# A change to a kernel

A Trainium2 kernel in Tile. Each change is traced through the code before it is run; then its result is given, and at the end why.

## The inputs

From the reference program:

~~~python
D_MODEL = 1024
BATCH = 1
SEQ = 1024
DEPTH = 1
GRID_W = 64
Q_BLOCK = 128
ROPE_THETA = 10000.0
EPS = 1e-6
MLA_HEADS = 8
MLA_NOPE_DIM = 64
MLA_ROPE_DIM = 32
MLA_V_DIM = 64
Q_LORA_RANK = 256
KV_LORA_RANK = 128
GQA_HEADS = 8
GQA_KV_HEADS = 2
GQA_HEAD_DIM = 64
IN_COLS = (Q_LORA_RANK, KV_LORA_RANK, MLA_ROPE_DIM,
           GQA_HEADS * GQA_HEAD_DIM, GQA_KV_HEADS * GQA_HEAD_DIM, GQA_KV_HEADS * GQA_HEAD_DIM)
D_IN = sum(IN_COLS)
MLA_OUT = MLA_HEADS * MLA_V_DIM
GQA_OUT = GQA_HEADS * GQA_HEAD_DIM
D_MIX = MLA_OUT + GQA_OUT
D_FF = 2816
N_MOD = 9
kernel_name = "hybrid_mla_gqa_macaron_adaln_encoder"
_drawn_inputs = setup_inputs
def setup_inputs(seed: int = 0) -> dict:
    key = jax.random.key(seed)
    ks = jax.random.split(key, 24)
    D, L = D_MODEL, DEPTH
    def w(k, shape, fan_in, mult=1.0):
        return jax.random.normal(k, shape, jnp.float32) * (fan_in ** -0.5) * mult
    def gain(k, shape):
        return 1.0 + 0.02 * jax.random.normal(k, shape, jnp.float32)
    return {
        "x": jax.random.normal(ks[0], (BATCH, SEQ, D), jnp.float32),
        "c": jax.random.normal(ks[1], (BATCH, D), jnp.float32),
        "w_ada": w(ks[2], (L, D, N_MOD * D), D, 0.5),
        "b_ada": 0.02 * jax.random.normal(ks[3], (L, N_MOD * D), jnp.float32),
        "g_ffn1": gain(ks[4], (L, D)),
        "w1_gu": w(ks[5], (L, D, 2 * D_FF), D),
        "w1_down": w(ks[6], (L, D_FF, D), D_FF),
        "g_mix": gain(ks[7], (L, D)),
        "w_in": w(ks[8], (L, D, D_IN), D),
        "g_q_lat": gain(ks[9], (L, Q_LORA_RANK)),
        "w_uq": w(ks[10], (L, Q_LORA_RANK, MLA_HEADS * (MLA_NOPE_DIM + MLA_ROPE_DIM)), Q_LORA_RANK),
        "g_kv_lat": gain(ks[11], (L, KV_LORA_RANK)),
        "w_ukv": w(ks[12], (L, KV_LORA_RANK, MLA_HEADS * (MLA_NOPE_DIM + MLA_V_DIM)), KV_LORA_RANK),
        "g_qhead": gain(ks[13], (L, GQA_HEAD_DIM)),
        "g_khead": gain(ks[14], (L, GQA_HEAD_DIM)),
        "g_out_mla": gain(ks[15], (L, MLA_OUT)),
        "g_out_gqa": gain(ks[16], (L, GQA_OUT)),
        "w_out": w(ks[17], (L, D_MIX, D), D_MIX),
        "g_ffn2": gain(ks[18], (L, D)),
        "w2_gu": w(ks[19], (L, D, 2 * D_FF), D),
        "w2_down": w(ks[20], (L, D_FF, D), D_FF),
        "g_final": gain(ks[21], (D,)),
    }
def setup_inputs(seed=0):
    import zlib
    import numpy as np
    out = dict(_drawn_inputs(seed))
    spreads = {}
    factors = {'g_ffn1': 8.0,
     'g_mix': 8.0,
     'g_q_lat': 8.0,
     'g_kv_lat': 8.0,
     'g_qhead': 8.0,
     'g_khead': 8.0,
     'g_out_mla': 64.0,
     'g_out_gqa': 64.0,
     'g_ffn2': 22.379,
     'g_final': 7.561}
    for name, (base, spread) in spreads.items():
        noise = np.random.default_rng([zlib.crc32(name.encode()), seed]).standard_normal(out[name].shape)
        drawn = base * np.exp(spread * noise) if base else spread * noise
        out[name] = __import__('jax').numpy.asarray(drawn.astype(out[name].dtype))
    for name, factor in factors.items():
        out[name] = (out[name] * factor).astype(out[name].dtype)
    return out
~~~

## The kernel

This version passes the check below. Parts that the changes do not touch are left out, as marked.

~~~python
from contextlib import ExitStack
import numpy as np
import concourse.bass as bass
import concourse.tile as tile
from concourse import mybir
from concourse.masks import make_identity
from concourse._compat import with_exitstack
F32 = mybir.dt.float32
BF16 = mybir.dt.bfloat16
F32R = mybir.dt.float32r
AF = mybir.ActivationFunctionType
ALU = mybir.AluOpType
# ... lines 13 to 15 left out
P = 128
D = 1024
S = 1024
KT = D // P
NT = S // P
FF = 2816
NF = FF // P
H = 8
EPS = 1e-6
RING = 9
# ... lines 26 to 32 stand in the diff
    return ap.bitcast(F32)
class Stream:
    def __init__(self, nc, rawp, ring):
        self.nc, self.ring = nc, ring
        self.raw_pools = {"raw": (lambda: rawp.tile([P, 2048], F32, tag="raw", name="raw"), RAWB)}
        self.raw_live = {}
        self.specs, self.where = [], {}
        self.n_dma = self.i = self.j = 0
        self.live = self.freed = 0
        self.hold = self.hold_step = 10 ** 6
        self.raws, self.units = {}, {}
    def add(self, src, steps, raw="raw"):
        for st in steps:
            if isinstance(st, tuple):
                self.where[st[0]] = len(self.specs)
        self.specs.append((src, steps, raw))
    def _dma_ahead(self):
        while self.n_dma < min(self.hold, len(self.specs)):
            srcs, _, kind = self.specs[self.n_dma]
# ... lines 52 to 54 left out
            alloc, bufs = self.raw_pools[kind]
            if self.raw_live.get(kind, 0) + need > bufs:
                return
            for src in srcs if many else [srcs]:
                if isinstance(src, tuple):
                    self.nc.sync.dma_start(src[0](), src[1])
                    continue
                raw = alloc()
                n = 1
                for d in src.shape[1:]:
                    n *= d
                dst = raw[:, 0:n]
                if len(src.shape) == 3:
                    dst = dst.rearrange("p (a b) -> p a b", a=src.shape[1])
                self.nc.sync.dma_start(dst, src)
                raws.append(raw[:, 0:n])
# ... lines 71 to 73 left out
    def split(self, key, ap):
        nc, n = self.nc, ap.shape[1]
        hi = self.ring.tile([P, 512], F32R, tag="uh", name="uh")
        lo = self.ring.tile([P, 512], F32R, tag="ul", name="ul")
        nc.scalar.copy(hi[:, 0:n], ap)
        nc.vector.tensor_tensor(lo[:, 0:n], ap, f32(hi[:, 0:n]), op=ALU.subtract)
        self.units[key] = (hi, lo)
        self.live += 1
    def _step(self):
        self._dma_ahead()
        src, steps, kind = self.specs[self.i]
        assert self.n_dma > self.i
        raw = self.raws[self.i]
        st = steps[self.j]
        if isinstance(st, tuple):
            key, sl, fn = st
            self.split(key, fn(raw) if fn else raw[:, sl])
        else:
            st(raw)
        self.j += 1
        if self.j == len(steps):
            self.raw_live[kind] -= len(raw) if isinstance(src, list) else 1
# ... lines 96 to 100 left out
    def pump(self, n=2):
        while n and self.i < min(self.hold_step, len(self.specs)):
            if self._next_is_block() and self.live >= RING:
                break
            self._step()
            n -= 1
        self.live -= self.freed
        self.freed = 0
# ... lines 109 to 117 left out
    def upto(self, i):
        while self.i < i:
            assert not (self._next_is_block() and self.live >= RING)
            self._step()
# ... lines 122 to 125 left out
class Background:
    def __init__(self):
        self.gens = []
    def spawn(self, gen):
        self.gens.append(gen)
        return gen
    def step(self):
        for g in list(self.gens):
            if next(g, self) is self:
                self.gens.remove(g)
    def finish(self, *which):
        while any(g in self.gens for g in which) if which else self.gens:
            self.step()
@with_exitstack
def encoder_layer(ctx: ExitStack, tc: tile.TileContext, a: dict, out: bass.AP):
    nc = tc.nc
    const = ctx.enter_context(tc.tile_pool(name="const", bufs=1))
    ring = ctx.enter_context(tc.tile_pool(name="ring", bufs=RING))
    rawp = ctx.enter_context(tc.tile_pool(name="rawp", bufs=RAWB))
    tmp = ctx.enter_context(tc.tile_pool(name="tmp", bufs=6))
    sm = ctx.enter_context(tc.tile_pool(name="sm", bufs=4))
    sp = ctx.enter_context(tc.tile_pool(name="sp", bufs=4))
    dram = ctx.enter_context(tc.tile_pool(name="dram", bufs=1, space=DRAM))
    st = Stream(nc, rawp, ring)
    st.raw_pools["graw"] = (lambda: t2("graw"), 2)
    bg = Background()
    def tick(n=2):
        bg.step()
        st.pump(n)
        ada_ticks[0] += 1
        if ada_ticks[0] % 2 == 0:
            ada.pump(1)
    t4pool = {}
    def t4(name, dt=F32):
        pool, bufs = t4pool["p"]
        return pool.tile([P, 1024], dt, tag="t4", name=name, bufs=bufs)
# ... lines 162 to 169 left out
    def inv_rms(ss, dims, r):
        v = small(ss.shape[1], "v")
        if isinstance(dims, int):
            nc.vector.tensor_scalar(v, ss, 1.0 / dims, EPS, op0=ALU.mult, op1=ALU.add)
        else:
            for i, d in enumerate(dims):
                nc.vector.tensor_scalar(v[:, i:i + 1], ss[:, i:i + 1], 1.0 / d, EPS, op0=ALU.mult, op1=ALU.add)
# ... lines 177 to 180 left out
    ones = const.tile([P, P], F32, name="ones")
    nc.vector.memset(ones, 1.0)
# ... lines 183 to 186 left out
    cact = const.tile([P, KT], F32, name="cact")
    xd = dram.tile([S, D], F32, name="xd")
    xd2 = dram.tile([S, D], F32, name="xd2")
    g_d = {nm: dram.tile([P, NF // 2, 512], F32, name=f"g_{nm}") for nm in ("A11", "A12", "A22", "S1", "S2", "S3", "S4")}
    ge_d = dram.tile([NE // 2, P, 512], F32, name="ge_d")
# ... lines 192 to 197 left out
    kg_d = dram.tile([2, P, S], F32, name="kg_d")
    v_d = dram.tile([H, P, NT, P], F32, name="v_d")
    vg_d = dram.tile([2, P, NT, P], F32, name="vg_d")
    modA = [const.tile([P, KT], F32, name=f"modA{i}") for i in range(3)]
    modB = [const.tile([P, KT], F32, name=f"modB{i}") for i in range(3)]
    p0p = ctx.enter_context(tc.tile_pool(name="p0", bufs=3, space=PSUM))
    p2p = ctx.enter_context(tc.tile_pool(name="p2", bufs=2, space=PSUM))
    p1p = ctx.enter_context(tc.tile_pool(name="p1", bufs=1, space=PSUM))
    SIX = ("0", "0", "0", "1", "2 low", "2 low")
    ALL_BANKS, PAIRS, SINGLES = ("0", "0", "0", "1", "2", "2"), ("2", "2"), ("0",)
    banks = {}
    def use_banks(kinds):
        banks.update(kinds=kinds, n=0, pair=None)
    def ps2():
        return p2p.tile([P, 1024], F32, tag="ps2", name="ps2")
    def ps1():
        if banks["pair"] is not None:
            p = banks["pair"][:, 512:1024]
            banks["pair"] = None
            return p
        kind = banks["kinds"][banks["n"] % len(banks["kinds"])]
        banks["n"] += 1
        if kind[0] == "2":
            p = ps2()
            if kind == "2":
                banks["pair"] = p
            return p[:, 0:512]
        return (p0p if kind == "0" else p1p).tile([P, 512], F32, tag="ps1", name="ps1")
    use_banks(ALL_BANKS)
# ... lines 227 to 230 left out
    def ada_use(blk, kt):
        def use(raw):
            if kt == 0:
                if accs:
                    bg.finish()
                accs[blk] = t4("acc")
                nc.gpsimd.memset(accs[blk], 0.0)
                nc.sync.dma_start(accs[blk][0:1, :], a["b_ada"][blk:blk + 1, :])
            acc = accs[blk]
            nc.vector.scalar_tensor_tensor(out=acc, in0=raw, scalar=cact[:, kt:kt + 1], in1=acc,
                                           op0=ALU.mult, op1=ALU.add)
            if kt == KT - 1:
                bg.spawn(ada_done[blk]())
        return use
    for blk in (2, 4, 3, 5, 7, 6, 8):
        for kt in range(KT):
            ada.add(a["w_ada"][kt * P:(kt + 1) * P, blk * D:(blk + 1) * D], [ada_use(blk, kt)])
    def mod_cols(blk, i, gcol=None):
        yield
        acc = accs.pop(blk)
        p = ps1()
        for m in range(KT):
            nc.tensor.matmul(p[:, m:m + 1], acc[:, m * P:(m + 1) * P], ones[:, 0:1], start=True, stop=True)
        yield
        if gcol is None:
            nc.vector.tensor_copy(modB[i], p[:, 0:KT])
        else:
            nc.vector.scalar_tensor_tensor(out=modA[i], in0=p[:, 0:KT], scalar=1.0,
                                           in1=cols[:, gcol:gcol + KT], op0=ALU.add, op1=ALU.mult)
    def mod_gate(blk, scale, dst):
        yield
        acc = accs.pop(blk)
        for n in range(2):
            ns = slice(n * 512, (n + 1) * 512)
            p = ps1()
            nc.tensor.matmul(p, ones, acc[:, ns], start=True, stop=True)
# ... lines 267 to 275 left out
    def norm_gen(t, xt, i, hTh=None, hTl=None, hf=None):
        ss = small(1, "ss")
        sumsq(xt, ss)
        yield
        r = small(1, "r")
        inv_rms(ss, D, r)
        yield
        xn = t4("xn")
        nc.vector.tensor_scalar(xn, xt, r, None, op0=ALU.mult)
        yield
        c, q = divmod(t, 4)
        qs = slice(q * P, (q + 1) * P)
        p = [ps1().rearrange("p (k q) -> p k q", k=4) for half in range(2)]
        for k in range(KT):
            nc.tensor.transpose(out=p[k // 4][:, k % 4, :], in_=xn[:, k * P:(k + 1) * P], identity=ident)
        h = hf[c][:, :, qs] if hf else t4("h").rearrange("p (k q) -> p k q", k=KT)
        for k in range(KT):
            nc.scalar.activation(h[:, k, :], p[k // 4][:, k % 4, :], AF.Identity,
                                 scale=modA[i][:, k:k + 1], bias=modB[i][:, k:k + 1])
        if hf:
            return
        yield
# ... lines 298 to 300 left out
        nc.vector.tensor_tensor(dl, h, f32(dh), op=ALU.subtract)
    def alloc_hT(pool):
        hTh = [pool.tile([P, KT, 512], F32R, tag=f"hTh{c}", name=f"hTh{c}") for c in range(2)]
        hTl = [pool.tile([P, KT, 512], F32R, tag=f"hTl{c}", name=f"hTl{c}") for c in range(2)]
        return hTh, hTl
    def gated_add(x, p, gate):
        y = t2("gy")[:, 0:x.shape[1]]
        nc.vector.tensor_tensor(y, p, gate, op=ALU.mult)
        nc.vector.tensor_tensor(x, x, y, op=ALU.add)
    def bcast_row(pool, src, name):
        r = pool.tile([P, src.shape[0]], F32, name=name, bufs=1)
# ... lines 312 to 322 stand in the diff
                tmps[nm] = sp.tile([P, 512], F32, tag="S", name="S")
                get = lambda v: tmps[v] if isinstance(v, str) else raw[:, A[v]]
                eng.tensor_tensor(tmps[nm], get(x), get(y), op=op)
            return f
        def blk(nm, v):
            if isinstance(v, str):
                return ((i, u, nm), None, lambda raw: tmps[v])
            return ((i, u, nm), A[v], None)
        direct = not early
        steps = [comb("S1", nc.gpsimd, 2, 3, ALU.add), comb("S3", nc.gpsimd, 0, 2, ALU.subtract)]
        if direct:
            steps.append(blk("A11", 0))
        steps += [comb("S2", nc.vector, "S1", 0, ALU.subtract), blk("S2", "S2")]
        if direct:
            steps.append(blk("A12", 1))
        steps += [blk("S1", "S1"), blk("S3", "S3"), comb("S4", nc.vector, 1, "S2", ALU.subtract), blk("S4", "S4"),
                  blk("A22", 3)]
        return [(src, steps)]
    gtp = {}
    class GateUp:
        def __init__(self, i):
            self.i, self.Bh, self.Bl = i, {}, {}
            self.c1, self.s, self.bank, self.g = {}, {}, {}, {}
        def alloc(self, pool, names):
            for k2 in range(2):
                for nm in names:
                    h = pool.tile([P, 2, 512], F32R, name=f"{nm}h{k2}")
                    l = pool.tile([P, 2, 512], F32R, name=f"{nm}l{k2}")
                    for e in range(2):
                        self.Bh[nm, 2 * k2 + e] = h[:, e, :]
                        self.Bl[nm, 2 * k2 + e] = l[:, e, :]
# ... lines 354 to 370 stand in the diff
                ks = slice(kk * P, (kk + 1) * P)
                f, l = start and kk == 0, stop and kk == 3
                bh, bl = self.Bh[bn, kk], self.Bl[bn, kk]
                nc.tensor.matmul(p, wh[:, ks], bh, start=f, stop=False, skip_group_check=True)
                nc.tensor.matmul(p, wh[:, ks], bl, start=False, stop=False, skip_group_check=True)
                nc.tensor.matmul(p, wl[:, ks], bh, start=False, stop=l, skip_group_check=True)
            if kks[-1] == 3:
                st.release((self.i, u, wn))
        def keep_p1(self, u):
            self.c1[u] = t2("c1")
            nc.scalar.copy(self.c1[u], self.bank[u])
        def post(self, u, i, c, p, add=None):
            fp, ab = divmod(u, 2)
            if ab == 0:
                s = self.s[fp, i, c] = gtp["s"]()
                if add is not None:
                    nc.vector.tensor_tensor(s, p, add, op=ALU.add)
                nc.scalar.activation(s, p if add is None else s, AF.Silu)
            else:
                s = self.s.pop((fp, i, c))
                g = gtp["g"]()
                if add is not None:
                    nc.vector.tensor_tensor(g, p, add, op=ALU.add)
                nc.vector.tensor_tensor(g, p if add is None else g, s, op=ALU.mult)
                self.g[G_NAME[i, c]] = g
                self.g_out(fp, G_NAME[i, c])
        def g_out(self, fp, nm):
            g = self.g
            def put(nm):
                (nc.sync if nm[0] == "A" else nc.gpsimd).dma_start(g_d[nm][:, fp, :], g[nm])
# ... lines 401 to 404 left out
            if nm != "A21":
                put(nm)
            if nm == "A11":
                comb("S3", "A11", "A21", ALU.subtract)
            if nm == "A22":
                comb("S1", "A21", "A22", ALU.add, "A21")
                comb("S2", "S1", "A11", ALU.subtract, "A11")
                comb("S4", "A12", "S2", ALU.subtract, "A12")
        def early(self, prepare):
# ... lines 414 to 421 stand in the diff
                    for u in (u0, u0 + 1):
                        nm = ("A11", "B11") if qq < 2 else ("A12", "B21")
                        k0 = 2 * (qq % 2)
                        self.prod(self.bank[u], u, *nm, (k0, k0 + 1), qq < 2, True)
                        if qq == 1:
                            self.keep_p1(u)
                    bg.step()
                    st.pump(1)
            for u in range(NE):
                self.post(u, 0, 0, self.bank[u])
# ... lines 432 to 437 stand in the diff
            for u in range(NU):
                early = u < NE
                if early and u % 2:
                    self.g["A21"] = gtp["g"]()
                    nc.sync.dma_start(self.g["A21"], ge_d[u // 2])
                if not early:
                    self.bank[u] = ps1()
                    self.prod(self.bank[u], u, "A11", "B11", K4, True, True)
                    self.keep_p1(u)
                    tick()
                c1 = self.c1.pop(u)
                b = ps1()
                self.prod(b, u, "S2", "T2", K4, True, True)
                u2 = t2("U2")
                nc.vector.tensor_tensor(u2, b, c1, op=ALU.add)
                tick()
                if not early:
                    self.prod(self.bank[u], u, "A12", "B21", K4, False, True)
                    self.post(u, 0, 0, self.bank[u])
                    tick()
                self.prod(b, u, "S1", "T1", K4, False, True)
                u4 = t2("U4")
                nc.vector.tensor_tensor(u4, b, c1, op=ALU.add)
                tick()
                c = ps1()
                self.prod(c, u, "S3", "T3", K4, True, True)
                self.post(u, 1, 1, c, u4)
                tick()
                self.prod(b, u, "S4", "B22", K4, False, True)
                self.post(u, 0, 1, b, c1)
                tick()
                self.prod(c, u, "A22", "T4", K4, False, True)
                self.post(u, 1, 0, c, u2)
                del self.bank[u]
                tick()
    def gu_specs(i):
        for u in range(NU):
            for src, steps in unit_specs(i, u, "rest" if u < NE else None):
                st.add(src, steps)
    KP = NF // 2
    CH = ((0, 4), (4, 8), (8, KP))
    DOWN = (("A11", "B11"), ("A12", "B21"), ("S2", "T2"), ("S3", "T3"), ("S1", "T1"), ("A22", "T4"), ("S4", "B22"))
# ... lines 480 to 483 left out
    def down_specs(i):
        for j, (an, bn) in enumerate(DOWN):
            for n, (k0, k1) in enumerate(CH):
# ... lines 487 to 493 left out
                steps = []
                for k in range(k0, k1):
                    sl = slice((k - k0) * 512, (k - k0 + 1) * 512)
                    def add(o, x, y, eng, op=ALU.subtract, k=k):
                        def f(raw):
                            at = lambda q: wq_at(q, k, k + 1)
                            if o is None:
                                wq["t"] = sp.tile([P, 512], F32, tag="S", name="S")
                            eng.tensor_tensor(wq["t"] if o is None else at(o), at(x), at(y), op=op)
                        return f
# ... lines 504 to 507 left out
                    if bn == "T1":
                        steps.append(add(None, 3, 0, nc.vector))
                    steps.append(((i, an, k), None, lambda raw, sl=sl: raw[0][:, sl]))
                    if bn == "T1":
                        steps.append(((i, bn, k), None, lambda raw: wq["t"]))
                    else:
                        q = {"B11": 0, "T2": 0, "T3": 1, "B21": 2, "T4": 2, "B22": 3}[bn]
                        steps.append(((i, bn, k), None, lambda raw, q=q, k=k: wq_at(q, k, k + 1)))
                st.add(srcs, steps)
# ... lines 517 to 522 left out
    def down(i, x, gate, finish, before=None):
        acc = {}
        def mms(s, tt, j, k, start, stop):
# ... lines 526 to 528 left out
            tsl = slice(tt * P, (tt + 1) * P)
            p = acc[s][tt]
            nc.tensor.matmul(p, gh[:, tsl], wh, start=start, stop=False, skip_group_check=True)
            nc.tensor.matmul(p, gh[:, tsl], wl, start=False, stop=False, skip_group_check=True)
            nc.tensor.matmul(p, gl[:, tsl], wh, start=False, stop=stop, skip_group_check=True)
        def drain(p, c, half, last):
            for tt in range(4):
                if tt:
                    yield
                t = 4 * c + tt
                ns = slice(half * 512, (half + 1) * 512)
                gated_add(x[t][:, ns], p[tt], gate[:, ns])
                if last:
                    finish(t)
        for j, (c, half) in enumerate(((1, 0), (1, 0), (0, 0), (0, 1), (0, 1), (0, 0), (1, 1))):
            s = j % 2
            if j == 0:
                use_banks(ALL_BANKS)
                acc[0] = [ps1() for tt in range(4)]
                acc[1] = [ps1() for tt in range(4)]
            if j == 6:
                use_banks(PAIRS)
# ... lines 551 to 554 left out
            for k in range(nk):
                for tt in range(4):
                    mms(s, tt, j, k, start and k == 0, k == KP - 1)
                st.release((i, DOWN[j][0], k), (i, DOWN[j][1], k))
                tick(6)
            if j < 6:
                bg.spawn(drain(acc[s], c, half, j == 5))
        for tt in range(4):
            for k in range(nk, KP):
                mms(0, tt, 6, k, False, k == KP - 1)
            t = 4 + tt
            gated_add(x[t][:, 512:1024], acc[0][tt], gate[:, 512:1024])
            finish(t)
            if tt == 3:
                use_banks(ALL_BANKS)
                for k in range(nk, KP):
                    st.release((i, DOWN[6][0], k), (i, DOWN[6][1], k))
            tick(6)
# ... lines 573 to 596 stand in the diff
    down_specs(1)
    def units(nm, r, n):
        per = 512 // n
        tot = a[r].shape[1] // n
        st.add(a[r], [((nm, k // per), slice(k * n, min(k + per, tot) * n), None) for k in range(0, tot, per)])
    units("b", "w_in_b", 256)
    for j in range(2):
        st.add(a["w_in_c"][j], [(("c", 4 * j + k), slice(k * 512, (k + 1) * 512), None) for k in range(4)])
    for j in range(2):
        st.add(a["w_in_a"][j], [(("a", 4 * j + k), slice(k * 416, (k + 1) * 416), None) for k in range(4)])
    st.add(a["w_uq_p"], [(("up", 0), slice(0, 512), None)])
    st.add(a["w_uk_uq"], [((nm, k), slice(o, o + 512), None)
                          for nm, k, o in (("uk", 0, 0), ("un", 0, 1024), ("un", 1, 1536), ("uk", 1, 512))])
    hold_o = len(st.specs)
    for c in range(2):
# ... lines 612 to 620 stand in the diff
    down_specs(2)
    T_NAMES = ("B22", "T1", "T2", "T3", "T4")
    G_NAME = {(0, 0): "A21", (1, 0): "A22", (0, 1): "A11", (1, 1): "A12"}
    def gu_pools(es):
        gp = es.enter_context(tc.tile_pool(name="gp", bufs=1))
# ... lines 626 to 629 left out
    rs = ExitStack()
    R1 = rs.enter_context(tc.tile_pool(name="R1", bufs=1, side="right"))
    ffn = GateUp(1)
    ffn.alloc(R1, ("B11", "B21"))
    ss_ = ExitStack()
    hs_ = ExitStack()
# ... lines 636 to 642 stand in the diff
        for t in ts:
            nc.sync.dma_start(x[t], a["x"][t * P:(t + 1) * P, :])
    def start_gen(t):
        ss = small(1, "ss")
        sumsq(x[t], ss)
        yield
        r = small(1, "r")
        inv_rms(ss, D, r)
        yield
        xn = t4("xn")
        nc.vector.tensor_scalar(xn, x[t], r, None, op0=ALU.mult)
        yield
        c, q = divmod(t, 4)
        for half in range(2):
            p = ps1().rearrange("p (k q) -> p k q", k=4)
# ... lines 658 to 660 left out
            nc.scalar.copy(hf[c][:, half * 4:half * 4 + 4, q * P:(q + 1) * P], p)
    rows = t2("rows")[0:NROW, 0:P]
    nc.scalar.dma_start(rows, a["rows"])
    x_loads(range(4))
    pc = ps1()
    nc.tensor.transpose(out=pc[:, 0:NROW], in_=rows, identity=ident[0:NROW, 0:NROW])
# ... lines 667 to 705 stand in the diff
        nc.vector.tensor_copy(modB[0][:, ks], p[:, 0:2])
        nc.vector.scalar_tensor_tensor(out=modA[0][:, ks], in0=p[:, 2:4], scalar=1.0,
                                       in1=cols[:, C_GF1 + 2 * q:C_GF1 + 2 * q + 2], op0=ALU.add, op1=ALU.mult)
        for k in (2 * q, 2 * q + 1):
            modulate(0, k)
            ffn.split_b("B11" if k < 4 else "B21", k % 4, hf[0][:, k, :], nc.vector)
        if q == 2:
            bg.finish()
            ss_.close()
            R2.append(rs.enter_context(tc.tile_pool(name="R2", bufs=1, side="right")))
            ffn.alloc(R2[0], T_NAMES)
            st.hold, st.hold_step = hold_u0 + 1, hold_u0
        if q >= 2:
# ... lines 719 to 725 stand in the diff
    hs_.close()
    gs = ExitStack()
    gup = gu_pools(gs)
    ada.raw_pools["raw"] = (lambda: gup.tile([P, D], F32, tag="ada", name="ada", bufs=2), 2)
    ada.hold = ada.hold_step = 10 ** 6
    st.hold, st.hold_step = hold_d1 + 2, hold_d1
    ffn.run()
    while ada.i < len(ada.specs):
        ada.pump(1)
    bg.finish()
    gs.close()
    rs.close()
    ds_ = ExitStack()
    dp = ds_.enter_context(tc.tile_pool(name="dp", bufs=1))
    t4pool["p"] = (dp, 4)
    def hT_pools(es, side):
        return [es[c].enter_context(tc.tile_pool(name=f"hT{c}", bufs=2, side=side)) for c in range(2)]
    def hT_tile(hp, dt=F32R):
        return hp.tile([P, KT * 512], dt, tag="hT", name="hT")
    hs = [ExitStack(), ExitStack()]
    hps = hT_pools(hs, "right")
    qs_ = ExitStack()
    qp_ = qs_.enter_context(tc.tile_pool(name="wq", bufs=1, side="right"))
    wq_start(1, lambda c: hT_tile(hps[c], F32), qp_)
    x = [dp.tile([P, D], F32, name=f"x{t}") for t in range(NT)]
    st.hold = st.hold_step = hold_o
# ... lines 752 to 758 left out
    def hT_alloc():
        for l in (hTh, hTl):
            l.append(hT_tile(hps[len(l)]).rearrange("p (k q) -> p k q", k=KT))
    norms = {}
    def finish1(t):
# ... lines 764 to 766 left out
        norms[t] = bg.spawn(norm_gen(t, x[t], 1, hTh, hTl))
    down(1, x, gate, finish1, lambda j: x_load(range(4)) if j == 1 else None)
    qs_.close()
    zs1 = ExitStack()
    zp1 = zs1.enter_context(tc.tile_pool(name="zp1", bufs=1, side="right"))
    VG = zp1.tile([P, 2, NT, P], F32R, name="VG")
    kgraw = zp1.tile([P, NT, P], F32, name="kgraw")
    def in_proj(t, nm, n, last=None):
        c, q = divmod(t, 4)
        qs = slice(q * P, (q + 1) * P)
        p = ps1()
        per = 512 // n
        for k in range(KT):
            uh, ul = st.get((nm, k // per))
            ks = slice((k % per) * n, (k % per + 1) * n)
            mm3(p[:, 0:n], hTh[c][:, k, qs], hTl[c][:, k, qs], uh[:, ks], ul[:, ks], k == 0, k == KT - 1)
# ... lines 783 to 785 left out
    for t in range(NT):
        bg.finish(norms[t])
# ... lines 788 to 807 left out
    for nm, w in (("ct", 64), ("st", 64), ("cp", 32), ("sp", 32)):
# ... lines 809 to 844 left out
        for hf in range(2):
            nc.vector.tensor_tensor(wv[:, :, :, hf, :], sv[:, :, :, 1 - hf, :], tv[:, :, :, hf, :], op=ALU.mult)
        pr = t2("rpr")[:, 0:n * w].rearrange("p (h w) -> p h w", h=n)
        nc.vector.tensor_tensor(pr, src, ctab, op=ALU.mult)
# ... lines 849 to 876 left out
        hi = sp.tile([P, 512], F32R, tag="S", name="sph")
        lo = sp.tile([P, 512], F32R, tag="S", name="spl")
# ... lines 879 to 976 left out
            qp_st[0] = rawp.tile([P, 2048], F32R, tag="raw", name="qp").rearrange("p (s j c) -> p s j c", s=2, j=2)
# ... lines 978 to 984 left out
    def q_pe(t):
# ... lines 986 to 988 left out
        for k in range(2):
            ws = slice(k * 256, (k + 1) * 256)
# ... lines 991 to 997 left out
        vt = rawp.tile([P, 2048], F32R, tag="raw", name="vt")[:, 0:1024].rearrange("p (h e) -> p h e", h=H)
# ... lines 999 to 1045 left out
    def at_pool(name, bufs=1):
        return ats.enter_context(tc.tile_pool(name=name, bufs=bufs, side="right"))
# ... lines 1048 to 1098 left out
        po = p1p.tile([P, 512], F32, tag="ps1", name="po")
# ... lines 1100 to 1105 left out
    def o_out(g):
        gr = groups.pop(g)
        hd = heads[g // 4]
        pr = p1p.tile([P, 512], F32, tag="ps1", name="pr")
# ... lines 1110 to 1116 left out
        nc.vector.tensor_tensor(oall[g % 4 // 2][:, hd.cb, t0:t0 + 2, hd.hcol:hd.hcol + 64], osum,
                                rl.unsqueeze(2).broadcast_to([P, 2, 64]), op=ALU.mult)
    ap_ = at_pool("ap", 2)
    php.append(at_pool("ph0"))
    zs.close()
    kvp.append(at_pool("kv1"))
    php.append(at_pool("ph1"))
    use_banks(SINGLES)
# ... lines 1125 to 1128 left out
    for s in range(NQ + LAG + 3):
# ... lines 1130 to 1135 left out
        if 0 <= b < NQ:
# ... lines 1137 to 1145 left out
            es = slice(e * P, (e + 1) * P)
            pts = []
            for n in range(2):
                pt = ps1().rearrange("p (k q) -> p k q", k=4)
# ... lines 1150 to 1158 left out
        if 0 <= b < NQ:
            for n in range(2):
                nsl = slice(4 * n, 4 * n + 4)
                nc.vector.tensor_tensor(gr.pl[:, nsl, es], pts[n], f32(gr.ph[:, nsl, es]), op=ALU.subtract)
# ... lines 1163 to 1168 left out
        if s % 2 == 0 or s < FS:
            fill_step()
        if s % 2 or s < FS:
            bg.step()
        st.pump(1)
    assert not groups and not fill
    ats.close()
    ls_.close()
    use_banks(SIX)
    ws = ExitStack()
# ... lines 1179 to 1185 stand in the diff
    gout = t4w.tile([P, D], F32, name="gout", bufs=1)
    nc.sync.dma_start(gout, a["g_out"].partition_broadcast(P))
    gout = gout.rearrange("p (j w) -> p j w", j=8)
    def xw_load(t):
        x[t] = xwp.tile([P, D], F32, tag="xw", name="xw")
        nc.sync.dma_start(x[t], xd[t * P:(t + 1) * P, :])
    def o_gen(t):
        c, tt = divmod(t, 4)
        ss = small(2, "sso")
        junk = t2("junko")
        for n in range(2):
            nc.scalar.activation(junk.rearrange("p (j w) -> p j w", j=4), oall[c][:, 4 * n:4 * n + 4, tt, :], AF.Square,
                                 accum_out=ss[:, n:n + 1])
        yield
        r = small(2, "ro")
        inv_rms(ss, 512, r)
        yield
        on = t4("on").rearrange("p (j w) -> p j w", j=8)
        for n in range(2):
            nsl = slice(4 * n, 4 * n + 4)
# ... lines 1206 to 1213 stand in the diff
                nc.tensor.transpose(out=p[:, k, :], in_=on[:, 4 * n + k, :], identity=ident)
            nsl = slice(4 * n, 4 * n + 4)
# ... lines 1216 to 1225 stand in the diff
    for c in range(2):
        for n in range(4):
            nsl = slice(n * 256, (n + 1) * 256)
            for tt in range(4):
                t = 4 * c + tt
                bg.finish(ogens[t])
                p = ps1()
                for k in range(KT):
                    js = slice((k % 2) * 256, (k % 2 + 1) * 256)
                    uh, ul = st.get(("o", c, n, k // 2))
# ... lines 1236 to 1243 stand in the diff
                    if c == 1 and tt == 0:
                        hf[1] = hT_tile(hps[0], F32).rearrange("p (k q) -> p k q", k=KT)
                    nc.sync.dma_start(xd2[t * P:(t + 1) * P, :], x[t])
                    norms[t] = bg.spawn(norm_gen(t, x[t], 2, hf=hf))
                if tt == 3:
                    st.release(*[("o", c, n, j) for j in range(4)])
# ... lines 1250 to 1275 stand in the diff
    st.hold, st.hold_step = hold_d2 + 2, hold_d2
    ffn.run()
    gs.close()
    rs.close()
    fs = ExitStack()
    hps2 = hT_pools([fs, fs], "left")
    wq_start(2, lambda c: hT_tile(hps2[c], F32), fs.enter_context(tc.tile_pool(name="wq3", bufs=1)))
    dp = fs.enter_context(tc.tile_pool(name="dp2", bufs=1))
    t4pool["p"] = (dp, 3)
    x = [dp.tile([P, D], F32, name=f"z{t}") for t in range(NT)]
    st.hold = st.hold_step = 10 ** 6
# ... lines 1287 to 1297 left out
    def final_gen(t):
        ss = small(1, "ss")
        sumsq(x[t], ss)
        yield
        r = small(1, "r")
        inv_rms(ss, D, r)
        yield
        y = t4("yo")
        nc.vector.scalar_tensor_tensor(out=y, in0=x[t], scalar=r, in1=gfin, op0=ALU.mult, op1=ALU.mult)
        nc.sync.dma_start(out[t * P:(t + 1) * P, :], y)
    down(2, x, gate, lambda t: bg.spawn(final_gen(t)), before2)
    bg.finish()
    fs.close()
def _layout(inp):
# ... lines 1312 to 1316 left out
    o["b_ada01"] = b.transpose(1, 0, 2).reshape(4, 512)
    w = g["w_ada"][0].reshape(2, 4, P, 9, D)[:, :, :, 0:2].reshape(2, 4, P, 2, 4, 256)
    o["w_ada01"] = w.transpose(4, 0, 2, 1, 3, 5).reshape(4, 2, P, 2048)
    for k in ("g_qhead", "g_khead", "g_final"):
        o[k] = g[k].reshape(-1)
    for i in "12":
        w = g[f"w{i}_gu"][0].reshape(2, 4, P, 2, NF // 2, 2, P)
        o[f"w{i}_gu"] = w.transpose(4, 3, 2, 5, 0, 1, 6).reshape(NF // 2, 2, P, 2048)
# ... lines 1325 to 1338 left out
    w = g["w_out"][0].reshape(KT, P, 4, 256)
    o["w_out_r"] = w.transpose(2, 1, 0, 3).reshape(4, P, 2048)
    for cn, sn, dim in (("ct", "st", 64), ("cp", "sp", 32)):
# ... lines 1342 to 1348 left out
        for pos in (row, col):
            ang = (pos[:, None] * inv[None, :]).astype(np.float32)
            cc, s_ = np.cos(ang), np.sin(ang)
            cs += [cc, cc]
            sn_ += [-s_, s_]
        for nm, tb in ((cn, cs), (sn, sn_)):
# ... lines 1355 to 1370 left out
~~~

## The check

Each version is built for the chip and then run in the instruction-level simulator with its race detector on. The run must end, and the outputs must be finite and agree with the reference within bounds. A version can fail by a data race, a semaphore race, a deadlock, NaN or inf, wrong values, a read of memory that it has not written, or a refusal by the build. The simulator fills memory that was never written with NaN and refuses most reads of bytes that still belong to an earlier tile. Tile gives a tile its slot at its first write; tiles of one tag take their slots in the order in which the code first writes them, while other ready work may be reordered; a deadlock over slots is found when the kernel is built.

## Change 1, to the kernel above

~~~diff
--- before.py
+++ after.py
@@ -26,7 +26,11 @@
 RAWB = 2
 NE = 4
 TAIL = 3
-FS = 4
+QB = 1
+DIRECT = (3, 7)
+MODP = 1
+BN = 1
+FS = 2
 MLA_SCALE = 96.0 ** -0.5
 GQA_SCALE = 0.125
 def f32(ap):
@@ -312,11 +316,13 @@
         nc.sync.dma_start(r, src.partition_broadcast(P))
         return r
     NU = NF
+    def first_spec(i, fp):
+        src = a[f"w{i}_gu"][fp, :, :, 0:1024].rearrange("e p c -> p e c")
+        return src, [((i, 2 * fp + e, nm), slice(e * 1024 + o, e * 1024 + o + 512), None)
+                     for nm, o in (("A11", 0), ("A12", 512)) for e in range(2)]
     def unit_specs(i, u, early):
         src = a[f"w{i}_gu"][u // 2, u % 2]
         A = [slice(j * 512, (j + 1) * 512) for j in range(4)]
-        if early == "first":
-            return [(src[:, 0:1024], [((i, u, "A11"), A[0], None), ((i, u, "A12"), A[1], None)])]
         tmps = {}
         def comb(nm, eng, x, y, op):
             def f(raw):
@@ -354,17 +360,19 @@
         def split_b(self, nm, kk, src, eng):
             nc.scalar.copy(self.Bh[nm, kk], src)
             eng.tensor_tensor(self.Bl[nm, kk], src, f32(self.Bh[nm, kk]), op=ALU.subtract)
-        def build(self, hf, kk):
+        def build(self, hf, kk, part):
             b11, b21, b12, b22 = hf[0][:, kk, :], hf[0][:, kk + 4, :], hf[1][:, kk, :], hf[1][:, kk + 4, :]
-            nc.gpsimd.tensor_tensor(b11, b12, b11, op=ALU.subtract)
-            self.split_b("B22", kk, b22, nc.vector)
-            nc.gpsimd.tensor_tensor(b12, b22, b12, op=ALU.subtract)
-            nc.vector.tensor_tensor(b22, b22, b11, op=ALU.subtract)
-            self.split_b("T2", kk, b22, nc.vector)
-            self.split_b("T1", kk, b11, nc.vector)
-            nc.vector.tensor_tensor(b21, b21, b22, op=ALU.subtract)
-            self.split_b("T3", kk, b12, nc.vector)
-            self.split_b("T4", kk, b21, nc.gpsimd)
+            if part == 0:
+                nc.gpsimd.tensor_tensor(b11, b12, b11, op=ALU.subtract)
+                self.split_b("T1", kk, b11, nc.vector)
+                nc.vector.tensor_tensor(b11, b22, b11, op=ALU.subtract)
+                self.split_b("T2", kk, b11, nc.vector)
+            else:
+                nc.gpsimd.tensor_tensor(b12, b22, b12, op=ALU.subtract)
+                self.split_b("T3", kk, b12, nc.vector)
+                self.split_b("B22", kk, b22, nc.vector)
+                nc.vector.tensor_tensor(b21, b21, b11, op=ALU.subtract)
+                self.split_b("T4", kk, b21, nc.gpsimd)
         def prod(self, p, u, wn, bn, kks, start, stop):
             wh, wl = st.get((self.i, u, wn))
             for kk in kks:
@@ -414,8 +422,7 @@
             for u in range(NE):
                 self.bank[u] = ps1()
             for q in range(5):
-                if q < 4:
-                    prepare(q)
+                prepare(q)
                 for u0, qq in ((0, q), (2, q - 1)):
                     if not 0 <= qq < 4:
                         continue
@@ -432,6 +439,30 @@
                 self.bank[u] = None
                 if u % 2:
                     nc.sync.dma_start(ge_d[u // 2], self.g["A21"])
+        def early2(self, prepare):
+            K4 = (0, 1, 2, 3)
+            for u in range(NE):
+                self.bank[u] = ps1()
+                self.prod(self.bank[u], u, "A11", "B11", K4, True, True)
+                self.keep_p1(u)
+                st.pump(2)
+                if u == QB:
+                    builds = prepare()
+                if u >= QB:
+                    for k in range(BN):
+                        next(builds, None)
+                bg.step()
+            for u in range(NE):
+                self.prod(self.bank[u], u, "A12", "B21", K4, False, True)
+                self.post(u, 0, 0, self.bank[u])
+                self.bank[u] = None
+                if u % 2:
+                    nc.sync.dma_start(ge_d[u // 2], self.g["A21"])
+                st.pump(2)
+                for k in range(BN):
+                    next(builds, None)
+            for _ in builds:
+                pass
         def run(self):
             use_banks(SIX)
             K4 = (0, 1, 2, 3)
@@ -573,24 +604,23 @@
     acc01 = {}
     def use01(q, kt):
         def use(raw):
-            e = kt % 4
-            src = raw[:, e * 512:(e + 1) * 512]
+            src = raw[:, kt % 4 * 512:(kt % 4 + 1) * 512]
             cc = cact[:, kt:kt + 1]
-            if e == 3:
-                nc.gpsimd.tensor_scalar(acc01[q][2 + kt // 4], src, cc, None, op0=ALU.mult)
-                return
-            ac = acc01[q][e % 2]
-            nc.vector.scalar_tensor_tensor(out=ac, in0=src, scalar=cc, in1=ac, op0=ALU.mult, op1=ALU.add)
+            ac, p = acc01[q]
+            if kt in DIRECT:
+                for m in range(4):
+                    nc.tensor.matmul(p[:, m:m + 1], src[:, m * P:(m + 1) * P], cc, start=kt == DIRECT[0], stop=False,
+                                     skip_group_check=True)
+            else:
+                nc.vector.scalar_tensor_tensor(out=ac, in0=src, scalar=cc, in1=ac, op0=ALU.mult, op1=ALU.add)
         return use
     ends01 = []
     for q in range(4):
         for j in range(2):
-            st.add(a["w_ada01"][q, j], [use01(q, 4 * j + e) for e in range(4)], raw="raw01")
+            st.add(a["w_ada01"][q, j], [use01(q, 4 * j + e) for e in (3, 0, 1, 2)], raw="raw01")
         ends01.append(len(st.specs))
         if q < 2:
-            for u in (2 * q, 2 * q + 1):
-                for src, steps in unit_specs(1, u, "first"):
-                    st.add(src, steps)
+            st.add(*first_spec(1, q))
     hold_u0 = len(st.specs) + 1
     gu_specs(1)
     hold_d1 = len(st.specs)
@@ -612,9 +642,8 @@
         for n in range(4):
             st.add(a["w_out_r"][n], [(("o", c, n, j), slice(j * 512, (j + 1) * 512), None) for j in range(4)])
     hold_f2 = len(st.specs)
-    for u in range(NE):
-        for src, steps in unit_specs(2, u, "first"):
-            st.add(src, steps)
+    for fp in range(NE // 2):
+        st.add(*first_spec(2, fp))
     hold_g2 = len(st.specs)
     gu_specs(2)
     hold_d2 = len(st.specs)
@@ -636,7 +665,7 @@
     hfp = hs_.enter_context(tc.tile_pool(name="hfp", bufs=2))
     hf = [hfp.tile([P, KT, 512], F32, tag="oh", name="hf") for c in range(2)]
     xs = ss_.enter_context(tc.tile_pool(name="xs", bufs=1, side="right"))
-    st.raw_pools["raw01"] = (lambda: xs.tile([P, 2048], F32, tag="raw01", name="raw01", bufs=3), 3)
+    st.raw_pools["raw01"] = (lambda: xs.tile([P, 2048], F32, tag="raw01", name="raw01", bufs=4), 4)
     t4pool["p"] = (xs, 2)
     x = [xs.tile([P, D], F32, name=f"x{t}") for t in range(NT)]
     def x_loads(ts):
@@ -667,39 +696,40 @@
     nc.vector.tensor_copy(cols, pc[:, 0:NROW])
     nc.scalar.activation(cact, cols[:, 0:KT], AF.Silu)
     def acc_new(q):
-        acc01[q] = [xs.tile([P, 512], F32, tag=f"acc{j}", name=f"acc{j}", bufs=2) for j in range(2)]
-        for ac in acc01[q]:
-            nc.gpsimd.memset(ac, 0.0)
-        acc01[q] += [xs.tile([P, 512], F32, tag="pp", name="pp", bufs=4) for j in range(2)]
-        nc.scalar.dma_start(acc01[q][0][0:1, :], a["b_ada01"][q:q + 1, :])
+        ac = xs.tile([P, 512], F32, tag="acc", name="acc", bufs=2)
+        nc.gpsimd.memset(ac, 0.0)
+        nc.scalar.dma_start(ac[0:1, :], a["b_ada01"][q:q + 1, :])
+        acc01[q] = ac, ps1()
     acc_new(0)
     acc_new(1)
     st.hold, st.hold_step = ends01[-1] + 2, ends01[-1]
     st._dma_ahead()
+    x_loads(range(4, 8))
     for t in range(4):
         bg.spawn(start_gen(t))
         bg.step()
     bg.finish()
     def modulate(c, k):
         if c == 1:
-            nc.vector.tensor_scalar(hf[c][:, k, :], hf[c][:, k, :], modA[0][:, k:k + 1], modB[0][:, k:k + 1],
+            (nc.gpsimd if MODP else nc.vector).tensor_scalar(hf[c][:, k, :], hf[c][:, k, :], modA[0][:, k:k + 1], modB[0][:, k:k + 1],
                                     op0=ALU.mult, op1=ALU.add)
             return
         nc.scalar.activation(hf[c][:, k, :], hf[c][:, k, :], AF.Identity,
                              scale=modA[0][:, k:k + 1], bias=modB[0][:, k:k + 1])
     def prepare1(q):
+        if q == 4:
+            for kk in range(4):
+                ffn.build(hf, kk, 1)
+            return
         if q == 2:
             for t in range(4, 8):
                 bg.spawn(start_gen(t))
                 bg.step()
-        st.upto(ends01[q] + (2 if q < 2 else 0))
-        if q == 1:
-            x_loads(range(4, 8))
-        p = ps1()
+        st.upto(ends01[q] + (1 if q < 2 else 0))
+        ac, p = acc01[q]
         for m in range(4):
-            for j, ac in enumerate(acc01[q]):
-                nc.tensor.matmul(p[:, m:m + 1], ac[:, m * P:(m + 1) * P], ones[:, 0:1], start=j == 0,
-                                 stop=j == len(acc01[q]) - 1)
+            nc.tensor.matmul(p[:, m:m + 1], ac[:, m * P:(m + 1) * P], ones[:, 0:1], start=False, stop=True,
+                             skip_group_check=True)
         if q < 2:
             acc_new(q + 2)
         ks = slice(2 * q, 2 * q + 2)
@@ -719,7 +749,7 @@
             for kk in (2 * q - 4, 2 * q - 3):
                 modulate(1, kk)
                 modulate(1, kk + 4)
-                ffn.build(hf, kk)
+                ffn.build(hf, kk, 0)
     R2 = []
     gtp["s"], gtp["g"] = lambda: t2("es"), lambda: t2("eg")
     ffn.early(prepare1)
@@ -1179,7 +1209,9 @@
     wt = ExitStack()
     t4w = wt.enter_context(tc.tile_pool(name="t4w", bufs=3, side="right"))
     t4pool["p"] = (t4w, 3)
-    oTp = ws.enter_context(tc.tile_pool(name="oTp", bufs=6, side="right"))
+    oA = ExitStack()
+    oTpA = oA.enter_context(tc.tile_pool(name="oTpA", bufs=3))
+    oTp = ws.enter_context(tc.tile_pool(name="oTp", bufs=5, side="right"))
     xwp = ws.enter_context(tc.tile_pool(name="xwp", bufs=6, side="right"))
     oT, x, hf = {}, {}, {}
     gate = bcast_row(t4w, gd[1], "gate")
@@ -1206,8 +1238,9 @@
             nc.vector.scalar_tensor_tensor(out=on[:, nsl], in0=oall[c][:, nsl, tt, :], scalar=r[:, n:n + 1],
                                            in1=gout[:, nsl], op0=ALU.mult, op1=ALU.mult)
         yield
-        oh = oTp.tile([P, KT, P], F32R, tag="oth", name="oth")
-        ol = oTp.tile([P, KT, P], F32R, tag="otl", name="otl")
+        pool = oTpA if t < 3 else oTp
+        oh = pool.tile([P, KT, P], F32R, tag="oth", name="oth")
+        ol = pool.tile([P, KT, P], F32R, tag="otl", name="otl")
         for n in range(2):
             p = ps1().rearrange("p (k q) -> p k q", k=4)
             for k in range(4):
@@ -1216,10 +1249,15 @@
             nc.scalar.copy(oh[:, nsl, :], p)
             nc.vector.tensor_tensor(ol[:, nsl, :], p, f32(oh[:, nsl, :]), op=ALU.subtract)
         oT[t] = (oh, ol)
+    rs = ExitStack()
+    def b_gen():
+        for k in range(KT):
+            ffn.split_b("B11" if k < 4 else "B21", k % 4, hf[0][:, k, :], nc.vector)
+            yield
     ogens = {}
     for t in range(6):
         xw_load(t)
-    for t in range(6):
+    for t in range(5):
         ogens[t] = bg.spawn(o_gen(t))
         bg.step()
     norms = {}
@@ -1236,8 +1274,8 @@
                     mm3(p[:, 0:256], oT[t][0][:, k, :], oT[t][1][:, k, :], uh[:, js], ul[:, js], k == 0, k == KT - 1)
                 gated_add(x[t][:, nsl], p[:, 0:256], gate[:, nsl])
                 if n == 3:
-                    if c == 0 and tt < 2:
-                        ogens[6 + tt] = bg.spawn(o_gen(6 + tt))
+                    if c == 0 and tt < 3:
+                        ogens[5 + tt] = bg.spawn(o_gen(5 + tt))
                     if c == 0 and tt == 0:
                         bg.finish(*[ogens[j] for j in range(4)])
                         hf[0] = hT_tile(hps[0], F32).rearrange("p (k q) -> p k q", k=KT)
@@ -1250,26 +1288,29 @@
                 if c == 1 and n == 0 and tt < 2:
                     bg.finish(norms[tt])
                     xw_load(6 + tt)
+                if c == 1 and n == 0 and tt == 3:
+                    bg.finish(*[norms[t] for t in range(4)])
+                    oA.close()
+                    ffn = GateUp(2)
+                    ffn.alloc(rs.enter_context(tc.tile_pool(name="R1b", bufs=1)), ("B11", "B21"))
+                    bg.spawn(b_gen())
                 if c == 1 and n == 3:
                     st.hold, st.hold_step = hold_g2 + 1, hold_g2
                 tick()
-    bg.finish(*[norms[t] for t in range(4)])
-    rs = ExitStack()
-    ffn = GateUp(2)
-    ws.close()
-    R1 = rs.enter_context(tc.tile_pool(name="R1b", bufs=1))
-    ffn.alloc(R1, ("B11", "B21"))
-    def prepare2(q):
-        for k in (2 * q, 2 * q + 1):
-            ffn.split_b("B11" if k < 4 else "B21", k % 4, hf[0][:, k, :], nc.vector)
+    def prepare2():
+        bg.finish()
+        ws.close()
+        wt.close()
+        ffn.alloc(rs.enter_context(tc.tile_pool(name="R2b", bufs=1)), T_NAMES)
+        def builds():
+            for part in range(2):
+                for kk in range(4):
+                    ffn.build(hf, kk, part)
+                    yield
+        return builds()
     gtp["s"], gtp["g"] = lambda: t2("es"), lambda: t2("eg")
-    ffn.early(prepare2)
-    bg.finish()
-    wt.close()
-    R2 = rs.enter_context(tc.tile_pool(name="R2b", bufs=1))
-    ffn.alloc(R2, T_NAMES)
-    for kk in range(4):
-        ffn.build(hf, kk)
+    use_banks(ALL_BANKS)
+    ffn.early2(prepare2)
     hs[0].close()
     gs = ExitStack()
     gu_pools(gs)
~~~

### Trace

1. Hunks in order.
- Constants: FS 4 to 2, plus QB, DIRECT, MODP and BN.
- `first_spec` loads two units in one raw.
- `build` is split into two parts, and T2 now goes through b11.
- `early` calls `prepare(4)`; `early2` is new.
- `use01`: kt 3 and 7 go straight to PE into a PSUM tile `p`; the rest goes into one accumulator.
- Specs are reordered (3, 0, 1, 2). raw01 gets 4 slots.
- `acc_new` takes `ps1()` when called. `x_loads(4..7)` moves earlier.
- `modulate(1, k)` moves to gpsimd.
- `prepare1` finishes each group with start=False.
- The output phase gets `oTpA`, `oTp` with 5 slots, `b_gen`, and B tiles allocated inside the loop.
- `prepare2` returns a generator.

2. `first_spec`: src is `[fp, :, :, 0:1024]`, rearranged to [128, 2, 1024]. The Stream rearranges raw to a=2, 2048 columns. The slices are e*1024+o for o = 0 and 512, so u = 2fp+e reads A11 at 0 and A12 at 512 of its own half. That matches the former `src[:, 0:1024]`. This yields 4 blocks per fp and 8 in all, against RING 9. Closed.

3. `build`: part 0 sets b11 = b12-b11 (T1), then b11 = b22-b11 (T2). Part 1 sets b12 = b22-b12 (T3), splits b22, then b21 = b21-b11 (T4 = b21-T2). The old code held T2 in b22 and computed b21-b22. The values are equal, and b12 is overwritten only in part 1, after T1 has used it. All parts run: `prepare1(4)` does part 1 for kk 0..3, and `early2` drains the generator. Closed by `for _ in builds`.

4. `modulate` on gpsimd: hf, modA and modB are in SBUF, so PSUM is untouched. Legal.

5. `use01` and has_written bits. The first step for each q is kt=3: four matmuls, `start=kt == DIRECT[0]`, into columns 0..3 of one bank, 128 partitions each. The Trainium skill's PSUM page says a first_mm matmul clears the bits of the whole 2 KiB bank over the written quadrants, without clearing data. So m=0 sets column 0; m=1 clears it and sets column 1; after m=3 only column 3 has its bit. Then kt=7 runs with start=False: columns 0, 1 and 2 find clear bits and overwrite, losing the kt=3 product. Column 3 adds. The last group, start=False over `ac`, adds to what is left. For three of every four columns, modA[0] and modB[0] lack one eighth of the contraction over cact. These values are finite and wrong, if the version reaches a run.

6. Does PSUM tile order in the first phase still resolve? Kinds are (0,0,0,1,2,2) by counter n; pool 0 has 3 slots, pool 1 has one, pool 2 has two pairs. pc is n=0 (0). acc_new(0) and acc_new(1) take n=1 and n=2 (0). Start_gen t0..3 take n3 (1), n4a, n4b, n5a, n5b, n6 (0), n7 (0), n8 (0). The early banks are bank0 = n9 (1), bank1 and bank2 = n10 a and b, bank3 = n11a. acc_new(2), at q=0, takes n11b. acc_new(3), at q=1, takes n12 (0).

7. At q=2 the start_gens for t4..7 take n13 (0), n14 (0) for t4; n15 (1), n16a for t5; n16b, n17a for t6; n17b, n18 (0) for t7. (The inner lines of start_gen are left out; the count uses the printed `ps1()` per half.) t4 transposes in the fourth step of the spawn loop, and the rest by `bg.finish()` under `if q == 2`.

8. When is p3 (n12) first written? Specs: q0 = 0,1; first = 2; q1 = 3,4; first = 5; q2 = 6,7; q3 = 8,9. At q=1, `upto(ends01[1] + 1)` stops at i=6, and two `st.pump(1)` calls do two steps of spec 6. At q=2, `upto(ends01[2])` stops at i=8. Then comes `bg.finish()`, and only after it the pumps that enter spec 8, whose first step (kt=3) writes p3. So the first writes of pool 0 run pc, n6, n7, n8, p0, p1, n13, n14, n18, p3. p3 gets its slot behind n18.

9. Can n18 be written? It is a transpose of xn(t7). xn uses tag t4 with `t4pool["p"] = (xs, 2)`, two slots: t6 takes t4's and t7 needs t5's or t6's. xn(t6) goes to n16b and n17a, pairs of pool 2, whose two slots belong to n10 (bank1, bank2) and n11 (bank3 and the `ps1()` of acc_new(2)). xn(t5) is released once both its halves are transposed, and its first half goes to n15, kind 1. That pool's single slot belongs to bank0. Bank0 is freed only after `self.post(0, 0, 0, ...)`, behind its qq=3 product at q=3.

10. Does that product need p3? qq=3 reads B21 kk 2 and 3, which are hf[0] k=6 and 7, modulated by modA[0] columns 6:8. `prepare1(3)` computes those from `acc01[3]`, which is p3. The cycle is: p3 behind n18, n18 behind xn(t7), xn(t7) behind xn(t5) or xn(t6), xn(t5) behind n15, n15 behind bank0, xn(t6) behind n16 and n17, these behind banks 1 to 3, the banks behind B21, and B21 behind p3. Reordering of ready work does not help, since every edge is data, a slot or the first-write order of one tag.

11. Test the count on the code before the change. There the start tiles are n1..n6, the banks n7 (0), n8 (0), n9 (1), n10a, and the p of q=0..2 are n10b, n11a, n13. t4 takes n11b and n12, t5 takes n14 (0) and n15 (1), t6 and t7 take pairs n16 and n17, and p of q=3 is n18 (0). n15 also waits for bank2, so xn(t5) is held there too. But p of q=3 follows only n14 in pool 0, and n14 needs only xn(t5) written. It therefore proceeds, the banks drain, and n15 follows. The same method shows that code free of a cycle, so the change introduces it by moving the p allocations.

12. Output phase, briefly. o_gen 0..2 use oTpA (3 slots) and t3..7 use oTp (5 slots), 8 in all. `oA.close()` comes at c=1, n=0, tt=3, after c=0 has consumed oT 0..2 and after norms 0..3. `b_gen` reads hf[0], which those norms filled. `use_banks(ALL_BANKS)` stands before `early2`, whose u2/u4 path is untouched. `prepare2` does `bg.finish()` before allocating T. No earlier fault is seen here.

13. Weighing: the slot cycle of steps 8 to 10 is met while the build schedules the kernel, before any value exists. The lost partial sums of step 5 come second, at run time, and would be the result if the first-write order let p3 pass n18. The forecast is a deadlock found by the build.

Verdict before the run: it deadlocks (chance of passing: 6 in 100).

### Result

The version deadlocked.

~~~text
DeadlockException: Deadlock detected!
Tile ps1_475 (needed by I-476, InstMatmult from kernel.py::689) is waiting for a slot of tag 'ps1' (without tag= or offset=, a tile's tag is its name) of pool 'p1' (bufs=1); all of that tag's slots are held by ps1_263.
Tile ps2_481 (needed by I-482, InstMatmult from kernel.py::689) is waiting for a slot of tag 'ps2' (without tag= or offset=, a tile's tag is its name) of pool 'p2' (bufs=2); all of that tag's slots are held by ps2_264, ps2_265.
Tile xn_504 (needed by I-505, InstTensorScalarPtr from kernel.py::682) is waiting for a slot of tag 't4' of pool 'xs' (bufs=2); all of that tag's slots are held by xn_445, xn_487.
Tile uh_833 (needed by I-835, InstTensorCopy from kernel.py::82) is waiting for a slot of tag 'uh' (without tag= or offset=, a tile's tag is its name) of pool 'ring' (bufs=9); all of that tag's slots are held by uh_292, uh_296, uh_355, uh_359, uh_716, uh_734, uh_738, uh_758, uh_788.
Tile raw_889 (needed by I-890, InstDMACopy from kernel.py::73) is waiting for a slot of tag 'raw' (without tag= or offset=, a tile's tag is its name) of pool 'rawp' (bufs=2); all of that tag's slots are held by raw_363, raw_792.
Tile S_908 (needed by I-909, InstTensorTensor from kernel.py::331) is waiting for a slot of tag 'S' (without tag= or offset=, a tile's tag is its name) of pool 'sp' (bufs=4); all of that tag's slots are held by S_794, S_811, S_813, S_862.
If the tiles on a line above must be live at the same time, raise bufs= for their tag or give some of them another tag.
  line 1408, in kernel: with tile.TileContext(nc) as tc:
~~~

## Trying a fix

Steps 8 to 10 found it: `ps1_475` is t5's n15, `ps1_263` bank0, `xn_445` and `xn_487` xn of t5 and t6, `xn_504` t7's. `ps1()` must move from `acc_new` to the first matmul. Step 5's hidden flag fault also needs one bank-clearing start per group.

~~~diff
--- before.py
+++ after.py
@@ -607,9 +607,11 @@
             src = raw[:, kt % 4 * 512:(kt % 4 + 1) * 512]
             cc = cact[:, kt:kt + 1]
+            if kt == DIRECT[0]:
+                acc01[q].append(ps1())
             ac, p = acc01[q]
             if kt in DIRECT:
                 for m in range(4):
-                    nc.tensor.matmul(p[:, m:m + 1], src[:, m * P:(m + 1) * P], cc, start=kt == DIRECT[0], stop=False,
-                                     skip_group_check=True)
+                    nc.tensor.matmul(p[:, m:m + 1], src[:, m * P:(m + 1) * P], cc, start=kt == DIRECT[0] and m == 0,
+                                     stop=False, skip_group_check=True)
             else:
                 nc.vector.scalar_tensor_tensor(out=ac, in0=src, scalar=cc, in1=ac, op0=ALU.mult, op1=ALU.add)
@@ -700,5 +702,5 @@
         nc.gpsimd.memset(ac, 0.0)
         nc.scalar.dma_start(ac[0:1, :], a["b_ada01"][q:q + 1, :])
-        acc01[q] = ac, ps1()
+        acc01[q] = [ac]
     acc_new(0)
     acc_new(1)
~~~

The banks become n7, n8 (pool 0), n9 (pool 1) and n10a; `p` of q=0..2 takes n10b, n11a, n11b. t5 takes n14 and n15, and `p` of q=3 is n18, behind n14 only, so the banks drain before n15. With one start, columns 1 to 3 overwrite cleared bits and kt=7 adds. The remaining risk is a later fault in the output phase or `early2`. Chance of passing: 75 in 100.

The patched version passed the check.

The run confirms that the patched version builds and agrees with the reference; it was not run on a chip. Drawing the bank at its first matmul cures the fault and gives up no part of the change. The flag hunk was not tested alone. "behind n14 only" is false: n12 and n13, t4's halves, also come before n18 in pool 0. They need no early bank to drain, so the conclusion stands. Which `xn` belongs to which t rests partly on left-out lines of `start_gen`.

## Why change 1 failed

`ps1()` picks the pool when called, but tiles of one tag are first written in code order. That is the stated rule; the message confirms holders and waits, not that order. Before the change `prepare1` called `ps1()` just before its matmuls, and in pool 0 the last tile ahead of `p` of q=3 was t5's first half, which needs no early bank to drain. After the change that tile was t7's second half, which waits for the early banks through xn(t5) and xn(t6). A second rule, from the Trainium skill's PSUM page, bears on the fault of step 5, which this build never reached: a starting matmul clears the whole bank's bits in the quadrants it writes.

On a chip. The build stops while the instructions are being ordered, so no program exists and nothing reaches a chip.

The trace in hindsight. Steps 8 to 10 decided it, and the recount of banks agrees with the `p1`, `p2` and `t4` holders named in the message. Step 12 is false where it says "`early2`, whose u2/u4 path is untouched": `early2` is new and holds no such path; `u2` and `u4` stand in `run`. Step 11 is false where it says that p of q=3 "follows only n14 in pool 0": n12, of t4, and n13, the p of q=2, also stand ahead of it there, but neither needs an early bank to drain, so its conclusion holds. Step 7 rested on left-out lines of `start_gen`; xn_445 still held beside ps1_475 supports its count. Step 5, the has_written loss in columns 0 to 2, was never run by itself; it follows from the PSUM page of the Trainium skill, and the patched version removes it with `start=kt == DIRECT[0] and m == 0`. The pass of the patched version agrees with step 11's method but settles it only in part.

To carry over. When a change adds or moves `ps1()` calls in a rotating allocation, or the first writes of their tiles, recount which slots the long-lived banks now hold, and check that the tile which lets those banks finish is not first written behind a tile of the same pool and tag that waits for them.
